# Source layout of the folded-norm statistics helper and of the hi/lo evacuation of the gated feed-forward activations

A Trainium2 kernel in raw Bass, reviewed for correctness before it was run.

## The reference

~~~python
import math
import jax, jax.numpy as jnp
from jax import lax
import numpy as np
D_MODEL = 1024
BATCH = 1
SEQ = 256
DEPTH = 1
CHUNK = 64
LEFT_CHUNKS = 8
BAND = LEFT_CHUNKS + 1
N_HEADS = 16
HEAD_DIM = 64
D_ATTN = N_HEADS * HEAD_DIM
MAX_REL = 128
D_RNN = D_MODEL
N_RG_BLOCKS = 16
RG_BLOCK = D_RNN // N_RG_BLOCKS
CONV_W = 4
RG_C = 8.0
D_FF = ((8 * D_MODEL // 3 + 255) // 256) * 256
IN_COLS = 3 * D_ATTN + 2 * D_RNN + 2 * D_MODEL
EPS = 1e-6
NEG_INF = -1e30
def rmsnorm(x, g):
    xf = x.astype(jnp.float32)
    var = jnp.mean(xf * xf, axis=-1, keepdims=True)
    return (xf * lax.rsqrt(var + EPS) * g.astype(jnp.float32)).astype(x.dtype)
def rel_bias_band(table):
    i = jnp.arange(CHUNK)[:, None]
    m = jnp.arange(BAND * CHUNK)[None, :]
    dist = i - m + LEFT_CHUNKS * CHUNK
    idx = jnp.clip(dist, -MAX_REL, MAX_REL) + MAX_REL
    return table[:, idx]
def chunked_band_attention(q, k, v, rel_table):
    B, S, _ = q.shape
    nc = S // CHUNK
    q = q.reshape(B, nc, CHUNK, N_HEADS, HEAD_DIM)
    k = k.reshape(B, nc, CHUNK, N_HEADS, HEAD_DIM)
    v = v.reshape(B, nc, CHUNK, N_HEADS, HEAD_DIM)
    pad = jnp.zeros((B, LEFT_CHUNKS, CHUNK, N_HEADS, HEAD_DIM), k.dtype)
    kp = jnp.concatenate([pad, k], axis=1)
    vp = jnp.concatenate([pad, v], axis=1)
    kb = jnp.concatenate([kp[:, j:j + nc] for j in range(BAND)], axis=2)
    vb = jnp.concatenate([vp[:, j:j + nc] for j in range(BAND)], axis=2)
    scale = 1.0 / math.sqrt(HEAD_DIM)
    s = jnp.einsum('bnqhd,bnkhd->bhnqk', q, kb).astype(jnp.float32) * scale
    s = s + rel_bias_band(rel_table).astype(jnp.float32)[None, :, None, :, :]
    key_chunk = jnp.arange(nc)[:, None] - LEFT_CHUNKS + (jnp.arange(BAND * CHUNK)[None, :] // CHUNK)
    valid = key_chunk >= 0
    s = jnp.where(valid[None, None, :, None, :], s, NEG_INF)
    p = jax.nn.softmax(s, axis=-1).astype(v.dtype)
    o = jnp.einsum('bhnqk,bnkhd->bnqhd', p, vb)
    return o.reshape(B, S, D_ATTN)
def causal_depthwise_conv(x, w, b):
    S = x.shape[1]
    xp = jnp.pad(x, ((0, 0), (CONV_W - 1, 0), (0, 0)))
    y = sum(xp[:, j:j + S] * w[j] for j in range(CONV_W))
    return y + b
def rg_lru(x, w_r, b_r, w_i, b_i, lam):
    B, S, D = x.shape
    xb = x.reshape(B, S, N_RG_BLOCKS, RG_BLOCK)
    r = jax.nn.sigmoid(jnp.einsum('bsnd,nde->bsne', xb, w_r).reshape(B, S, D) + b_r)
    i = jax.nn.sigmoid(jnp.einsum('bsnd,nde->bsne', xb, w_i).reshape(B, S, D) + b_i)
    log_a = -RG_C * r.astype(jnp.float32) * jax.nn.softplus(-lam.astype(jnp.float32))
    a = jnp.exp(log_a)
    mult = jnp.sqrt(-jnp.expm1(2.0 * log_a))
    bx = mult * (i * x).astype(jnp.float32)
    def combine(left, right):
        a1, b1 = left
        a2, b2 = right
        return a1 * a2, a2 * b1 + b2
    _, h = lax.associative_scan(combine, (a, bx), axis=1)
    return h.astype(x.dtype)
def first_inputs(seed: int = 0) -> dict:
    key = jax.random.key(seed)
    ks = jax.random.split(key, 20)
    L = DEPTH
    def nrm(k, shape, fan_in):
        return jax.random.normal(k, shape, jnp.float32) * (fan_in ** -0.5)
    x = jax.random.normal(ks[0], (BATCH, SEQ, D_MODEL), jnp.float32)
    norm_mix_g = 1.0 + 0.05 * jax.random.normal(ks[1], (L, D_MODEL), jnp.float32)
    w_in = nrm(ks[2], (L, D_MODEL, IN_COLS), D_MODEL)
    b_merge = 0.01 * jax.random.normal(ks[3], (L, 2 * D_MODEL), jnp.float32)
    rel_table = 0.5 * jax.random.normal(ks[4], (L, N_HEADS, 2 * MAX_REL + 1), jnp.float32)
    w_attn_out = nrm(ks[5], (L, D_ATTN, D_MODEL), D_ATTN)
    conv_w = nrm(ks[6], (L, CONV_W, D_RNN), CONV_W)
    conv_b = 0.01 * jax.random.normal(ks[7], (L, D_RNN), jnp.float32)
    w_rg_r = nrm(ks[8], (L, N_RG_BLOCKS, RG_BLOCK, RG_BLOCK), RG_BLOCK)
    b_rg_r = 0.01 * jax.random.normal(ks[9], (L, D_RNN), jnp.float32)
    w_rg_i = nrm(ks[10], (L, N_RG_BLOCKS, RG_BLOCK, RG_BLOCK), RG_BLOCK)
    b_rg_i = 0.01 * jax.random.normal(ks[11], (L, D_RNN), jnp.float32)
    u = jax.random.uniform(ks[12], (L, D_RNN), jnp.float32, 0.9, 0.999)
    a0 = u ** (1.0 / RG_C)
    rg_lambda = jnp.log(a0) - jnp.log1p(-a0)
    w_rnn_out = nrm(ks[13], (L, D_RNN, D_MODEL), D_RNN)
    w_o = nrm(ks[14], (L, D_MODEL, D_MODEL), D_MODEL)
    norm_ffn_g = 1.0 + 0.05 * jax.random.normal(ks[15], (L, D_MODEL), jnp.float32)
    w_ffn_in = nrm(ks[16], (L, D_MODEL, 2 * D_FF), D_MODEL)
    w_ffn_out = nrm(ks[17], (L, D_FF, D_MODEL), D_FF)
    final_norm_g = 1.0 + 0.05 * jax.random.normal(ks[18], (D_MODEL,), jnp.float32)
    return {"x": x, "norm_mix_g": norm_mix_g, "w_in": w_in, "b_merge": b_merge,
            "rel_table": rel_table, "w_attn_out": w_attn_out, "conv_w": conv_w,
            "conv_b": conv_b, "w_rg_r": w_rg_r, "b_rg_r": b_rg_r, "w_rg_i": w_rg_i,
            "b_rg_i": b_rg_i, "rg_lambda": rg_lambda, "w_rnn_out": w_rnn_out, "w_o": w_o,
            "norm_ffn_g": norm_ffn_g, "w_ffn_in": w_ffn_in, "w_ffn_out": w_ffn_out,
            "final_norm_g": final_norm_g}
def first_block(x, norm_mix_g, w_in, b_merge, rel_table, w_attn_out, conv_w, conv_b,
              w_rg_r, b_rg_r, w_rg_i, b_rg_i, rg_lambda, w_rnn_out, w_o,
              norm_ffn_g, w_ffn_in, w_ffn_out, final_norm_g):
    h = x
    splits = [D_ATTN, 2 * D_ATTN, 3 * D_ATTN, 3 * D_ATTN + D_RNN,
              3 * D_ATTN + 2 * D_RNN, 3 * D_ATTN + 2 * D_RNN + D_MODEL]
    for l in range(DEPTH):
        xn = rmsnorm(h, norm_mix_g[l])
        u = jnp.einsum('bsd,de->bse', xn, w_in[l])
        q, k, v, xr, gr, ga, gb = jnp.split(u, splits, axis=-1)
        ya = chunked_band_attention(q, k, v, rel_table[l]) @ w_attn_out[l]
        xc = causal_depthwise_conv(xr, conv_w[l], conv_b[l])
        hr = rg_lru(xc, w_rg_r[l], b_rg_r[l], w_rg_i[l], b_rg_i[l], rg_lambda[l])
        yb = (hr * jax.nn.gelu(gr)) @ w_rnn_out[l]
        gates = jax.nn.sigmoid(jnp.concatenate([ga, gb], axis=-1) + b_merge[l])
        g_a, g_b = jnp.split(gates, 2, axis=-1)
        h = h + (g_a * ya + g_b * yb) @ w_o[l]
        hn = rmsnorm(h, norm_ffn_g[l])
        gu = hn @ w_ffn_in[l]
        g, up = jnp.split(gu, 2, axis=-1)
        h = h + (jax.nn.silu(g) * up) @ w_ffn_out[l]
    return rmsnorm(h, final_norm_g)
DEPTH_2 = 2
N_A = DEPTH_2 // 2
N_B = DEPTH_2 - N_A
D_FF_2 = ((8 * D_MODEL // 3 + 127) // 128) * 128
FFN_RES_SCALE = 0.5
D_A = 2 * D_MODEL
CHUNK_2 = 128
SGU_GROUPS = 8
SGU_GROUP_DIM = D_A // SGU_GROUPS
SB_HEADS = 16
SB_HEAD_DIM = D_MODEL // SB_HEADS
SB_KV_HEADS = 4
SB_GROUP = SB_HEADS // SB_KV_HEADS
Q_BLOCK = 128
NORM_EPS = 1e-6
LN_EPS = 1e-5
def rms_norm(x, g):
    xf = x.astype(jnp.float32)
    y = xf * lax.rsqrt(jnp.mean(xf * xf, axis=-1, keepdims=True) + NORM_EPS)
    return (y * g.astype(jnp.float32)).astype(x.dtype)
def layer_norm(x, g, b):
    xf = x.astype(jnp.float32)
    mu = jnp.mean(xf, axis=-1, keepdims=True)
    xc = xf - mu
    var = jnp.mean(xc * xc, axis=-1, keepdims=True)
    y = xc * lax.rsqrt(var + LN_EPS) * g.astype(jnp.float32) + b.astype(jnp.float32)
    return y.astype(x.dtype)
def swiglu(h, w_in, w_out):
    gu = h @ w_in
    gate, up = jnp.split(gu, 2, axis=-1)
    return (jax.nn.silu(gate) * up) @ w_out
def chunked_sgu(h, w_in, ln_g, ln_b, w_s, b_s, w_out):
    B, S, _ = h.shape
    z = jax.nn.gelu(h @ w_in)
    u, v = jnp.split(z, 2, axis=-1)
    v = layer_norm(v, ln_g, ln_b)
    v = v.reshape(B, S // CHUNK_2, CHUNK_2, SGU_GROUPS, SGU_GROUP_DIM)
    causal = jnp.tril(jnp.ones((CHUNK_2, CHUNK_2), dtype=w_s.dtype))
    ws = w_s * causal[None]
    v = jnp.einsum('gts,bnsgc->bntgc', ws, v) + b_s.T[None, None, :, :, None]
    v = v.reshape(B, S, D_A)
    return (u * v) @ w_out
def stick_breaking_attention(q, k, v):
    B, S = q.shape[0], q.shape[1]
    nb = S // Q_BLOCK
    scale = 1.0 / math.sqrt(SB_HEAD_DIM)
    qf = (q.astype(jnp.float32) * scale).reshape(B, nb, Q_BLOCK, SB_KV_HEADS, SB_GROUP, SB_HEAD_DIM)
    qf = jnp.moveaxis(qf, 1, 0)
    kf = k.astype(jnp.float32)
    vf = v.astype(jnp.float32)
    key_pos = jnp.arange(S)
    def one_block(args):
        qb, bi = args
        q_pos = bi * Q_BLOCK + jnp.arange(Q_BLOCK)
        mask = key_pos[None, :] < q_pos[:, None]
        z = jnp.einsum('bqkgd,bskd->bkgqs', qb, kf)
        log_1m_beta = jnp.where(mask, jax.nn.log_sigmoid(-z), 0.0)
        rev = lax.cumsum(log_1m_beta, axis=4, reverse=True)
        excl = jnp.concatenate([rev[..., 1:], jnp.zeros_like(rev[..., :1])], axis=-1)
        a = jnp.where(mask, jnp.exp(jax.nn.log_sigmoid(z) + excl), 0.0)
        o = jnp.einsum('bkgqs,bskd->bqkgd', a, vf)
        return o.reshape(B, Q_BLOCK, SB_HEADS * SB_HEAD_DIM)
    o = lax.map(one_block, (qf, jnp.arange(nb)))
    o = jnp.moveaxis(o, 0, 1).reshape(B, S, SB_HEADS * SB_HEAD_DIM)
    return o.astype(q.dtype)
def second_inputs(seed: int = 0) -> dict:
    key = jax.random.key(seed)
    ks = jax.random.split(key, 20)
    f32 = jnp.float32
    nrm = lambda k, shape, fan_in: jax.random.normal(k, shape, f32) * (fan_in ** -0.5)
    gain = lambda k, shape: 1.0 + 0.02 * jax.random.normal(k, shape, f32)
    HD = SB_HEADS * SB_HEAD_DIM
    KVD = SB_KV_HEADS * SB_HEAD_DIM
    return {
        "x": jax.random.normal(ks[0], (BATCH, SEQ, D_MODEL), f32),
        "ffn_norm": gain(ks[1], (DEPTH_2, 2, D_MODEL)),
        "ffn_w_in": nrm(ks[2], (DEPTH_2, 2, D_MODEL, 2 * D_FF_2), D_MODEL),
        "ffn_w_out": nrm(ks[3], (DEPTH_2, 2, D_FF_2, D_MODEL), D_FF_2),
        "mix_norm": gain(ks[4], (DEPTH_2, D_MODEL)),
        "a_w_in": nrm(ks[5], (N_A, D_MODEL, 2 * D_A), D_MODEL),
        "a_ln_g": gain(ks[6], (N_A, D_A)),
        "a_ln_b": 0.02 * jax.random.normal(ks[7], (N_A, D_A), f32),
        "a_w_s": 0.5 * nrm(ks[8], (N_A, SGU_GROUPS, CHUNK_2, CHUNK_2), CHUNK_2),
        "a_b_s": gain(ks[9], (N_A, SGU_GROUPS, CHUNK_2)),
        "a_w_out": nrm(ks[10], (N_A, D_A, D_MODEL), D_A),
        "kv_norm": gain(ks[11], (D_MODEL,)),
        "w_kv": nrm(ks[12], (D_MODEL, 2 * KVD), D_MODEL),
        "b_w_q": nrm(ks[13], (N_B, D_MODEL, HD), D_MODEL),
        "b_w_o": nrm(ks[14], (N_B, HD, D_MODEL), HD),
        "final_norm": gain(ks[15], (D_MODEL,)),
    }
def second_block(x, ffn_norm, ffn_w_in, ffn_w_out, mix_norm, a_w_in, a_ln_g, a_ln_b, a_w_s,
              a_b_s, a_w_out, kv_norm, w_kv, b_w_q, b_w_o, final_norm):
    B, S, _ = x.shape
    k_shared = None
    v_shared = None
    for i in range(DEPTH_2):
        if i == N_A:
            kv = rms_norm(x, kv_norm) @ w_kv
            k_flat, v_flat = jnp.split(kv, 2, axis=-1)
            k_shared = k_flat.reshape(B, S, SB_KV_HEADS, SB_HEAD_DIM)
            v_shared = v_flat.reshape(B, S, SB_KV_HEADS, SB_HEAD_DIM)
        x = x + FFN_RES_SCALE * swiglu(rms_norm(x, ffn_norm[i, 0]), ffn_w_in[i, 0], ffn_w_out[i, 0])
        h = rms_norm(x, mix_norm[i])
        if i < N_A:
            x = x + chunked_sgu(h, a_w_in[i], a_ln_g[i], a_ln_b[i], a_w_s[i], a_b_s[i], a_w_out[i])
        else:
            j = i - N_A
            q = (h @ b_w_q[j]).reshape(B, S, SB_HEADS, SB_HEAD_DIM)
            x = x + stick_breaking_attention(q, k_shared, v_shared) @ b_w_o[j]
        x = x + FFN_RES_SCALE * swiglu(rms_norm(x, ffn_norm[i, 1]), ffn_w_in[i, 1], ffn_w_out[i, 1])
    return rms_norm(x, final_norm)
def setup_inputs(seed=0):
    out = dict(first_inputs(seed))
    for name, value in second_inputs(seed + 1).items():
        if name != "x":
            out[name + "_2"] = value
    return out
def reference(
    x, norm_mix_g, w_in, b_merge, rel_table, w_attn_out, conv_w, conv_b, w_rg_r, b_rg_r, w_rg_i,
    b_rg_i, rg_lambda, w_rnn_out, w_o, norm_ffn_g, w_ffn_in, w_ffn_out, final_norm_g,
    ffn_norm_2, ffn_w_in_2, ffn_w_out_2, mix_norm_2, a_w_in_2, a_ln_g_2, a_ln_b_2, a_w_s_2,
    a_b_s_2, a_w_out_2, kv_norm_2, w_kv_2, b_w_q_2, b_w_o_2, final_norm_2,
):
    x = first_block(
        x, norm_mix_g, w_in, b_merge, rel_table, w_attn_out, conv_w, conv_b, w_rg_r, b_rg_r,
        w_rg_i, b_rg_i, rg_lambda, w_rnn_out, w_o, norm_ffn_g, w_ffn_in, w_ffn_out,
        final_norm_g,
    )
    return second_block(
        x, ffn_norm_2, ffn_w_in_2, ffn_w_out_2, mix_norm_2, a_w_in_2, a_ln_g_2, a_ln_b_2,
        a_w_s_2, a_b_s_2, a_w_out_2, kv_norm_2, w_kv_2, b_w_q_2, b_w_o_2, final_norm_2,
    )
_drawn_inputs = setup_inputs
def setup_inputs(seed=0):
    import zlib
    import numpy as np
    out = dict(_drawn_inputs(seed))
    spreads = {}
    factors = {'b_merge': 25.842,
     'conv_b': 3.2,
     'b_rg_r': 45.292,
     'b_rg_i': 30.01,
     'ffn_norm_2': 3.855,
     'mix_norm_2': 3.931,
     'a_ln_g_2': 32.289,
     'a_ln_b_2': 32.185,
     'a_b_s_2': 4.838,
     'kv_norm_2': 19.639,
     'final_norm_2': 8.295}
    for name, (base, spread) in spreads.items():
        noise = np.random.default_rng([zlib.crc32(name.encode()), seed]).standard_normal(out[name].shape)
        drawn = base * np.exp(spread * noise) if base else spread * noise
        out[name] = __import__('jax').numpy.asarray(drawn.astype(out[name].dtype))
    for name, factor in factors.items():
        out[name] = (out[name] * factor).astype(out[name].dtype)
    return out
~~~

## The kernel before

This version passed the check below.

Parts that the change does not touch are left out, as marked.

~~~python
from contextlib import ExitStack
import concourse.bass as bass
from concourse import mybir
F32 = mybir.dt.float32
F32R = mybir.dt.float32r
ALU = mybir.AluOpType
ACT = mybir.ActivationFunctionType
AX = mybir.AxisListType.X
P = 128
D = 1024
S = 256
NH = S // P
KD = D // P
DFF = 2816
GW = 256
NJ = DFF // GW
HEADS = 16
HD = 64
EPS = 1e-6
LN_EPS = 1e-5
NEG = -1e30
TAB = 384
DA = 2 * D
NG = 8
NKV = 4
GRP = HEADS // NKV
RING = 3
CH = 2048
C_IN = 0
C_AO = C_IN + 28
C_RO = C_AO + 4
C_WO = C_RO + 4
C_F0 = C_WO + 4
C_F1 = C_F0 + 3 * NJ
C_AI = C_F1 + 3 * NJ
C_AW = C_AI + 16
C_F2 = C_AW + 8
C_F3 = C_F2 + 3 * NJ
C_KV = C_F3 + 2
C_Q = C_F3 + 3 * NJ + 2
C_BO = C_Q + 4
C_F4 = C_BO + 4
N_CHUNKS = C_F4 + 3 * NJ
SLABS = [("v", 0), ("xr", 0), ("xr", 1), ("q", 0), ("k", 0), ("q", 1), ("k", 1), ("v", 1),
         ("gr", 0), ("gr", 1), ("ga", 0), ("ga", 1), ("gb", 0), ("gb", 1)]
COL0 = {"q": 0, "k": D, "v": 2 * D, "xr": 3 * D, "gr": 4 * D, "ga": 5 * D, "gb": 6 * D}
FM_SLABS = ("q", "k", "xr", "gr")
HEAD0 = 11
GATE0 = 5
N_IN, N_F0, N_END1, N_F1, N_AI, N_F2, N_F3, N_Q, N_F4, N_END2 = range(10)
N_NORMS = 10
U_MERGE, U_WO, U_F0, U_F1, U_AW, U_F2, U_F3, U_BO, U_F4 = range(-1, 8)
T_IN, T_MERGE, T_F0, T_F1, T_AI, T_F2, T_F3, T_Q, T_F4 = range(9)
G_IN, G_F0, G_F1, G_AI, G_F2, G_KV, G_F3, G_Q, G_F4, G_END1 = range(P, P + 80, 8)
def build(nc, d, out):
    ctx = ExitStack()
    with ctx:
        def sb(name, shape, dt=F32):
            return ctx.enter_context(nc.sbuf_tensor(name, shape, dt))
        def sem(name):
            return ctx.enter_context(nc.semaphore(name))
        ps = ctx.enter_context(nc.psum_tensor("ps", [P, 8, 512], F32))
# ... lines 63 to 65 left out
        X = sb("X", [P, NH, D])
        xn = sb("xn", [P, NH, D])
        xT_hi = sb("xT_hi", [P, KD, S], F32R)
        xT_lo = sb("xT_lo", [P, KD, S], F32R)
        oT_hi = sb("oT_hi", [P, KD, S], F32R)
        oT_lo = sb("oT_lo", [P, KD, S], F32R)
        ident = sb("ident", [P, P])
        ones = sb("ones", [P, P])
# ... lines 74 to 80 left out
        R = sb("R", [P, S])
# ... lines 82 to 86 left out
        rstd = sb("rstd", [P, 2 * N_NORMS])
        nf = sb("nf", [P, 4])
        minus_half = sb("minus_half", [P, 1])
        row_b = sb("row_b", [P, D])
# ... lines 91 to 132 left out
        skew = nc.dram_tensor("skew", (HEADS, P * TAB), F32, kind="Internal").ap()
# ... lines 134 to 196 left out
        s_hT = sem("s_hT")
        s_hhi = sem("s_hhi")
        s_hlo = sem("s_hlo")
        s_ln = sem("s_ln")
# ... lines 201 to 215 left out
        s_k = sem("s_k")
        s_v = sem("s_v")
        s_q = sem("s_q")
        s_z = sem("s_z")
        s_ab = sem("s_ab")
        s_ze = sem("s_ze")
        s_zl = sem("s_zl")
        s_zsp = sem("s_zsp")
        s_zls = sem("s_zls")
        s_zm = sem("s_zm")
        s_ex = sem("s_ex")
        s_zd = sem("s_zd")
        s_za = sem("s_za")
        s_zam = sem("s_zam")
        s_zo = sem("s_zo")
        s_zhi = sem("s_zhi")
        s_zlo = sem("s_zlo")
        def acc(h, base=0):
            return ps[:, base + 2 * h:base + 2 * h + 2, :].rearrange("p b n -> p (b n)")
        def slab_banks(s):
            return 4 + 2 * (s % 2)
        def f32(ap):
            return ap.bitcast(F32)
        def gain(g, k):
            return g_f1[:, k:k + 1] if g == G_F1 else cols[:, g + k:g + k + 1]
        def chunk_gain(c):
            for c0, n, g in ((C_IN, 28, G_IN), (C_AI, 16, G_AI), (C_KV, 2, G_KV), (C_Q, 4, G_Q)):
                if c0 <= c < c0 + n:
                    return g, 4 * ((c - c0) % 2)
            for c0, g in ((C_F0, G_F0), (C_F1, G_F1), (C_F2, G_F2), (C_F3, G_F3), (C_F4, G_F4)):
                if c in (c0, c0 + 1):
                    return g, 4 * (c - c0)
                c0 += 2 if c0 == C_F3 else 0
                if c in (c0 + 2, c0 + 3):
                    return g, 4 * (c - c0 - 2)
                if c0 + 5 <= c < c0 + 3 * NJ - 1 and (c - c0 - 5) % 3 < 2:
                    return g, 4 * ((c - c0 - 5) % 3)
            return None
        block = ctx.enter_context(nc.Block())
        @block.sync
        def _(sp):
            def load(c, slot):
                sp.dma_start(raw[:, slot, :], d["stream"][c, :, :]).then_inc(s_raw[slot], 16)
            for h in range(NH):
                sp.dma_start(X[:, h, :], d["x"][h * P:(h + 1) * P, :]).then_inc(s_x[h], 16)
                if h == 0:
                    sp.dma_start(rows[:, :, :], d["params"].rearrange("(a r) n -> r a n", a=2)
                                 ).then_inc(s_par, 16)
            for c in range(RING):
                load(c, c)
            with sp.Fori(0, N_CHUNKS // RING - 1) as i:
                for slot in range(RING):
                    sp.wait_ge(s_lo, i * RING + (slot + 1))
                    sp.dma_start(raw[:, slot, :], d["stream"][bass.ds(i * RING + (RING + slot), 1), :, :]
                                 .rearrange("o p n -> p (o n)")).then_inc(s_raw[slot], 16)
            for c in range(N_CHUNKS // RING * RING, N_CHUNKS):
                sp.wait_ge(s_lo, c - RING + 1)
                load(c, c % RING)
            for h in range(NH):
                sp.wait_ge(s_xn, XN_END + h + 1)
                sp.dma_start(out[h * P:(h + 1) * P, :], xn[:, h, :]).then_inc(s_out, 16)
            sp.wait_ge(s_out, 32)
        @block.gpsimd
        def _(pool):
            def norm(n):
                for h in range(NH):
                    i = 2 * n + h
                    pool.wait_ge(s_sq, i + 1)
                    pool.tensor_scalar(var[:, i:i + 1], ss[:, i:i + 1], 1.0 / D, EPS,
                                       ALU.mult, ALU.add).then_inc(s_var, 1)
                    pool.wait_ge(s_var, i + 1)
                    pool.tensor_tensor(rstd[:, i:i + 1], var[:, i:i + 1], minus_half[:, :],
                                       ALU.pow).then_inc(s_rstd, 1)
            def norm_f1():
                for h in range(NH):
                    i, j, a, b = 2 * N_F1 + h, 2 * N_END1 + h, nf[:, 2 * h:2 * h + 1], nf[:, 2 * h + 1:2 * h + 2]
                    r = rstd[:, j:j + 1]
                    pool.wait_ge(s_rstd, j + 1)
                    pool.tensor_tensor(a, r, r, ALU.mult).then_inc(s_nf, 1)
                    pool.wait_ge(s_nf, 3 * h + 1)
                    pool.wait_ge(s_sq, i + 1)
                    pool.tensor_tensor(b, a, ss[:, i:i + 1], ALU.mult).then_inc(s_nf, 1)
                    pool.wait_ge(s_nf, 3 * h + 2)
                    pool.tensor_scalar(var[:, i:i + 1], b, 1.0 / D, EPS,
                                       ALU.mult, ALU.add).then_inc(s_var, 1)
                    pool.wait_ge(s_var, i + 1)
                    pool.tensor_tensor(a, var[:, i:i + 1], minus_half[:, :],
                                       ALU.pow).then_inc(s_nf, 1)
                    pool.wait_ge(s_nf, 3 * h + 3)
                    pool.tensor_tensor(rstd[:, i:i + 1], a, r, ALU.mult).then_inc(s_rstd, 1)
            def all_rows(dst, src):
                n = dst.shape[1]
                return pool.dma_start(dst, src.rearrange("(o n) -> o n", o=1).broadcast_to([P, n]))
            pool.memset(minus_half[:, :], -0.5).then_inc(s_const, 1)
            pool.memset(ident[:, :], 0.0).then_inc(s_const, 1)
            pool.wait_ge(s_const, 2)
            pool.affine_select(out=ident[:, :], in_=ident[:, :], compare_op=ALU.not_equal, fill=1.0,
                               base=0, pattern=[[-1, P]], channel_multiplier=1).then_inc(s_const, 1)
            pool.memset(ones[:, :], 1.0).then_inc(s_const, 1)
            norm(N_IN)
            pool.wait_ge(s_const, 4)
            pool.affine_select(out=later[:, :], in_=ones[:, :], compare_op=ALU.is_gt, fill=0.0,
                               base=0, pattern=[[-1, P]], channel_multiplier=1).then_inc(s_const, 1)
            pool.affine_select(out=before[:, :], in_=ones[:, :], compare_op=ALU.is_gt, fill=0.0,
                               base=0, pattern=[[1, P]], channel_multiplier=-1).then_inc(s_const, 1)
            pool.memset(mem[:, 15776:15776 + 2048], 0.0).then_inc(s_z0, 1)
            pool.memset(xrp[:, :, 0:3], 0.0).then_inc(s_z0, 1)
            pool.wait_ge(s_z0, 2)
            for g, name in enumerate(("w_rg_r", "w_rg_i")):
                src = d[name].rearrange("(t b) i o -> b i t o", b=2)
                for b in range(2):
                    pool.dma_start(w_bd[b * HD:(b + 1) * HD, g, :, b * HD:(b + 1) * HD],
                                   src[b]).then_inc(s_wbd, 16)
            def merge_bias(s):
                all_rows(row_b[:, (s % 2) * 512:(s % 2 + 1) * 512],
                         d["b_merge"][(s - 10) * 512:(s - 9) * 512]).then_inc(s_bm[s % 2], 16)
            merge_bias(10)
            merge_bias(11)
            def copies(i):
                pool.dma_start(skew[i].rearrange("(q n) -> q n", n=TAB),
                               d["rel_rev"][i:i + 1, :].broadcast_to([P, TAB])
                               ).then_inc(s_skew[i % 3], 16)
            for i in range(3):
                copies(i)
            for i in range(HEADS):
                if i >= 3:
                    pool.wait_ge(s_sb, i - 2)
                slot = bias_t[:, i % 3, :]
                pool.wait_ge(s_skew[i % 3], 16 * (i // 3 + 1))
                for off, c0, n in ((128, 0, 128), (0, 128, 256)):
                    src = skew[i, 0:P * (TAB - 1)].rearrange(
                        "(q n) -> q n", n=TAB - 1)[:, P - 1 + off:P - 1 + off + n]
                    pool.dma_start(slot[:, c0:c0 + n], src).then_inc(s_bias[i % 3], 16)
                pool.wait_ge(s_bias[i % 3], 32 * (i // 3 + 1))
                pool.memset(bias_t[0:64, i % 3, 64:128], NEG)
                pool.memset(bias_t[0:64, i % 3, 320:384], NEG).then_inc(s_mask, 1)
                if i + 3 < HEADS:
                    copies(i + 3)
            for s in (12, 13):
                pool.wait_ge(s_bsum, 2 * (s - 11))
                merge_bias(s)
            pool.wait_ge(s_bsum, 8)
            all_rows(row_b[:, :], d["final_norm_g"]).then_inc(s_g1, 16)
            norm(N_F0)
            pool.wait_ge(s_xup, 4 * U_WO + 4)
            all_rows(ln_g, d["a_ln_g_2"]).then_inc(s_ln, 16)
            all_rows(ln_b, d["a_ln_b_2"]).then_inc(s_ln, 16)
            pool.dma_start(ws_r, d["a_w_s_2"].rearrange("g t s -> t g s")).then_inc(s_ws, 16)
            pool.wait_ge(s_ws, 16)
            pool.affine_select(out=ws_r, in_=ws_r, compare_op=ALU.is_ge, fill=0.0, base=0,
                               pattern=[[0, NG], [-1, P]], channel_multiplier=1).then_inc(s_wsm, 1)
            norm(N_END1)
            norm_f1()
            pool.wait_ge(s_xg, 2)
# ... lines 370 to 402 left out
        def _(pe):
# ... lines 404 to 409 left out
            ALL = slice(None)
            XT = (xT_hi, xT_lo)
            OT = (oT_hi, oT_lo)
# ... lines 413 to 734 left out
            BLOCKS = ((0, 0), (0, 1), (1, 1))
# ... lines 736 to 764 left out
                    pe.wait_ge(s_zlo, 1)
                rows_ = slice(HD * (j % 2), HD * (j % 2) + HD)
                v = [v_b[:, h, j * HD:(j + 1) * HD] for h in range(NH)]
                a_ = z_a[:, j % 2, :, :]
                pe.matmul(ps[rows_, 6, :], v[0], a_[:, 0, :], start=True, stop=True)
                pe.matmul(ps[rows_, 7, :], v[0], a_[:, 1, :], start=True, stop=False)
                pe.matmul(ps[rows_, 7, :], v[1], a_[:, 2, :], start=False, stop=True).then_inc(s_zo, 1)
            turn_x(U_F3, 1)
            for s in range(2):
                for a in range(2):
                    split(C_Q + 2 * s + a)
                    fm_cols(C_Q + 2 * s + a, a, slab_banks(s), T_Q if s == 0 else None,
                            (lambda: logits(a)) if s == 1 else None)
                    if (s, a) == (0, 0):
                        token_scale(1)
            for j in range(NKV):
                sums(j)
                if j + 2 < NKV:
                    logits(j + 2)
                if j == 1:
                    pe.wait_ge(s_q, 4)
                if j >= 1:
                    weigh(j - 1)
            def b_out(n):
                split(C_BO + n)
                pe.wait_ge(s_zlo, n // 2 + 1)
                if n < 3:
                    tm_rows(C_BO + n, OT, 2 * n, 0, n == 0, False)
                else:
                    last_rows(C_BO + 3, OT, 6, U_BO)
            pe.wait_ge(s_zls, 3 * NKV)
            pe.wait_ge(s_zd, 3 * NKV)
            b_out(0)
            weigh(NKV - 1)
            for n in range(1, 4):
                b_out(n)
            feed_forward(4, C_F4, U_BO, T_F4, U_F4)
        @block.scalar
        def _(act):
            def hi_parts(slot, gains=None):
                if gains is None:
                    act.activation(w_hi[:, slot, :], raw[:, slot, :], ACT.Copy).then_inc(s_hi, 1)
                    return
                for k in range(4):
                    piece = slice(512 * k, 512 * k + 512)
                    m = act.activation(w_hi[:, slot, piece], raw[:, slot, piece], ACT.Copy,
                                       scale=gain(gains[0], gains[1] + k))
                m.then_inc(s_hi, 1)
            def hi(c):
                if c >= N_CHUNKS:
                    return
                act.wait_ge(s_raw[c % RING], 16 * (c // RING + 1))
                if c >= RING:
                    act.wait_ge(s_mm, 2 * (c - RING) + 2)
                hi_parts(c % RING, chunk_gain(c))
            def squares(n, h):
                act.activation(xn[:, h, :], X[:, h, :], ACT.Square,
                               accum_out=ss[:, 2 * n + h:2 * n + h + 1]).then_inc(s_sq, 1)
            def turned(t, h):
                for g in range(2):
                    act.wait_ge(s_turn, 4 * t + 2 * h + g + 1)
                    b = TURN_BASE[t] + 2 * h + g
                    act.activation(xT_hi[:, 4 * g:4 * g + 4, h * P:(h + 1) * P],
                                   ps[:, b, :].rearrange("p (k n) -> p k n", k=4),
                                   ACT.Copy).then_inc(s_xhi, 1)
            def boundary(t, n, u):
                for h in range(NH):
                    turned(t, h)
                    act.wait_ge(s_xup, 4 * u + 2 * h + 2)
                    act.wait_ge(s_sq, 2 * n)
                    squares(n, h)
            def feed_forward(f, c0, n, after_first=None):
                j0 = f * NJ
                def h_hi(j, t0=0):
                    act.wait_ge(s_hT, j + 1)
                    act.activation(oT_hi[:, t0:t0 + 2, :], ps[:, 6, :].rearrange("p (t s) -> p t s", t=2),
                                   ACT.Copy).then_inc(s_hhi, 1)
                def gate(c, j, banks=4):
                    for h in range(NH):
                        act.wait_ge(s_mm, c * 2 + (h + 1))
                        i = 2 * n + h
                        act.activation(silu[:, h, :], ps[:, banks + h, 0:GW], ACT.Silu,
                                       scale=rstd[:, i:i + 1]).then_inc(s_silu, 1)
                def next_hi(m, i, gains=None):
                    slot = (c0 + m) % RING
                    act.wait_ge(s_raw[slot], i * 16 + 16 * ((c0 + m + RING) // RING + 1))
                    act.wait_ge(s_mm, i * 6 + (2 * (c0 + m) + 2))
                    hi_parts(slot, gains)
                hi(c0 + 3)
                act.wait_ge(s_rstd, 2 * n + 2)
                gate(c0 + 1, j0, 6)
                hi(c0 + 4)
                if after_first is not None:
                    after_first()
                    c0 += 2
                h_hi(j0)
                hi(c0 + 5)
                gate(c0 + 3, j0 + 1)
                hi(c0 + 6)
                hi(c0 + 7)
                g = chunk_gain(c0 + 5)[0]
                with act.Fori(0, NJ - 3) as i:
                    h_hi(i + (j0 + 1))
                    next_hi(5, i, (g, 0))
                    gate(i * 3 + (c0 + 6), i + (j0 + 2))
                    next_hi(6, i, (g, 4))
                    next_hi(7, i)
                e = c0 + 3 * NJ - 1
                j = j0 + NJ - 1
                h_hi(j - 1)
                hi(e)
                gate(e - 2, j)
                hi(e + 1)
                h_hi(j, 2)
                hi(e + 2)
            act.preload_act_table_set("exp_and_others")
            for h in range(NH):
                act.wait_ge(s_x[h], 16)
                squares(N_IN, h)
            turned(T_IN, 0)
            act.wait_ge(s_parc, 1)
            act.wait_ge(s_raw[0], 16)
            for k in range(4):
                piece = slice(512 * k, 512 * k + 512)
                act.activation(w_hi[:, 0, piece], raw[:, 0, piece], ACT.Copy,
                               scale=gain(G_IN, k)).then_inc(s_hi0 if k < 3 else s_hi, 1)
            turned(T_IN, 1)
            hi(1)
            act.wait_ge(s_sp, 1)
            act.activation(spt[:, 1, :], spt[:, 0, :], ACT.Exp, scale=-1.0).then_inc(s_spe, 1)
            def band_exp(i):
                act.wait_ge(s_max, 2 * i + 2)
                for h, (c0, n) in enumerate(((0, P), (P, S))):
                    act.activation(sbuf_s[:, i % 2, c0:c0 + n], sbuf_s[:, i % 2, c0:c0 + n], ACT.Exp,
                                   bias=stat[:, i % 2, h:h + 1],
                                   accum_out=stat[:, i % 2, 2 + h:3 + h]).then_inc(s_exp, 1)
            def copy_p(i):
                act.wait_ge(s_pt, i + 1)
                act.activation(pT[:, i % 2, :], ps[:, i % 2, 0:384], ACT.Copy).then_inc(s_ptc, 1)
            def o_hi(t):
                act.wait_ge(s_pv, 2 * t + 2)
                act.activation(oT_hi[:, t, :], ps[:, 3, 0:S],
                               ACT.Copy).then_inc(s_ohi, 1)
            def gate_functions(t):
                act.wait_ge(s_gt, t + 1)
                if t == 0:
                    act.wait_ge(s_sp, SP_DONE)
                if t >= 1:
                    act.wait_ge(s_rd, 3 * t)
                for g in range(2):
                    act.activation(rg_t[:, g, :], ps[:, 2, g * S:(g + 1) * S], ACT.Tanh, scale=0.5,
                                   bias=half_b[:, 8 * g + t:8 * g + t + 1]).then_inc(s_ra, 1)
# ... lines 917 to 921 left out
            for c in range(28):
# ... lines 923 to 932 left out
                if c % 2:
# ... lines 934 to 936 left out
                    for h in range(NH):
# ... lines 938 to 944 left out
                        if kind == "xr":
                            act.wait_ge(s_z0, 2)
                            act.activation(xrp[:, 4 * n + 2 * h:4 * n + 2 * h + 2, 3:3 + S],
                                           src.rearrange("p (t s) -> p t s", t=2),
                                           ACT.Copy).then_inc(s_slab, 1)
                            continue
                        if kind == "gr":
# ... lines 952 to 954 left out
                        else:
                            dst = qk[:, 2 * n + (kind == "k"), h * 512:(h + 1) * 512]
                        fn = ACT.Gelu_apprx_tanh if kind == "gr" else ACT.Copy
                        act.activation(dst, src, fn).then_inc(s_slab, 1)
            o_hi(KD - 1)
# ... lines 960 to 962 left out
            for n in range(4):
                if n == 0:
                    hi(C_AO + n + RING)
                    act.wait_ge(s_mm, 2 * C_AO)
                    for h in range(2):
                        act.wait_ge(s_y, h + 1)
                        act.activation(xT_hi[:, 4 * h:4 * h + 4, :], xc[:, 4 * h:4 * h + 4, :],
                                       ACT.Copy).then_inc(s_yhi, 1)
                else:
                    hi(C_AO + n + RING)
# ... lines 973 to 982 left out
            feed_forward(0, C_F0, N_F0)
            boundary(T_F1, N_END1, U_F0)
            hi(C_F1 + 2)
            for h in range(NH):
                act.wait_ge(s_xg, h + 1)
                act.wait_ge(s_sq, 2 * N_F1)
                squares(N_F1, h)
            feed_forward(1, C_F1, N_F1)
            boundary(T_AI, N_AI, U_F1)
            hi(C_AI + 2)
            def uv_hi(g):
                act.wait_ge(s_uvT, g + 1)
                if g >= 2:
                    act.wait_ge(s_mm, 2 * (C_AW + g - 2) + 2)
                act.activation(oT_hi[:, 2 * (g % 2):2 * (g % 2) + 2, :],
                               ps[:, 6 + g % 2, :].rearrange("p (t s) -> p t s", t=2),
                               ACT.Copy).then_inc(s_uhi, 1)
            for s in range(8):
                for a in range(2):
# ... lines 1002 to 1012 left out
                    if (s, a) == (2, 0):
                        act.wait_ge(s_wsT, 1)
                        act.activation(ws_t, ps[:, 0:2, :].rearrange("p b (g s) -> p (b g) s", s=P),
                                       ACT.Copy).then_inc(s_wsc, 1)
                    hi(c + RING)
                    if (s, a) == (7, 0):
# ... lines 1019 to 1025 left out
            def copy_R(n):
                act.wait_ge(s_R, n + 1)
                act.activation(R[:, :], ps[:, 0, 0:S], ACT.Copy).then_inc(s_Rc, 1)
            def values():
                copy_R(0)
                hi(C_KV + RING)
                act.wait_ge(s_mm, 2 * (C_KV + 1) + 2)
                for h in range(NH):
                    i = 2 * N_F3 + h
                    act.activation(v_b[:, h, :], ps[:, 5, h * 256:(h + 1) * 256], ACT.Copy,
                                   scale=rstd[:, i:i + 1]).then_inc(s_v, 1)
                hi(C_KV + 1 + RING)
# ... lines 1038 to 1065 left out
            def z_hi(m):
                act.wait_ge(s_zo, 2 * m + 2)
                act.activation(oT_hi[:, 4 * m:4 * m + 4, :].rearrange("p g (h t) -> p h g t", h=NH),
                               ps[:, 6:8, :].rearrange("p h (g t) -> p h g t", g=GRP),
                               ACT.Copy).then_inc(s_zhi, 1)
            hi(C_Q + 4)
            z_magnitude(0)
# ... lines 1073 to 1076 left out
            z_magnitude(2)
            weights(0)
            log_part(2)
            z_magnitude(3)
            weights(1)
            log_part(3)
            weights(2)
            z_hi(0)
            hi(C_Q + 6)
            weights(3)
            hi(C_BO + RING)
            z_hi(1)
            for n in range(1, 3):
                hi(C_BO + n + RING)
            boundary(T_F4, N_F4, U_BO)
            hi(C_F4 + 2)
            feed_forward(4, C_F4, N_F4)
            for h in range(NH):
                act.wait_ge(s_xup, 4 * U_F4 + 2 * h + 2)
                act.wait_ge(s_sq, 2 * N_END2)
                squares(N_END2, h)
        @block.vector
        def _(dve):
            def lo_parts(slot, gains=None, k0=0, k1=4):
                if gains is None:
                    piece = slice(512 * k0, 512 * k1)
                    m = dve.tensor_tensor(w_lo[:, slot, piece], raw[:, slot, piece],
                                          f32(w_hi[:, slot, piece]), ALU.subtract)
                else:
                    for k in range(k0, k1):
                        piece = slice(512 * k, 512 * k + 512)
                        m = dve.scalar_tensor_tensor(out=w_lo[:, slot, piece], in0=raw[:, slot, piece],
                                                     scalar=gain(gains[0], gains[1] + k),
                                                     in1=f32(w_hi[:, slot, piece]),
                                                     op0=ALU.mult, op1=ALU.subtract)
                if k1 == 4:
                    m.then_inc(s_lo, 1)
            def lo(c, k0=0, k1=4):
                if c >= N_CHUNKS:
                    return
                dve.wait_ge(s_hi, c + 1)
                lo_parts(c % RING, chunk_gain(c), k0, k1)
            def turned(t, h):
                for g in range(2):
                    dve.wait_ge(s_xhi, 4 * t + 2 * h + g + 1)
                    x = (slice(None), slice(4 * g, 4 * g + 4), slice(h * P, (h + 1) * P))
                    b = TURN_BASE[t] + 2 * h + g
                    dve.tensor_tensor(xT_lo[x], ps[:, b, :].rearrange("p (k n) -> p k n", k=4),
                                      f32(xT_hi[x]), ALU.subtract).then_inc(s_xlo, 1)
            def computed(c, u, h, n):
                if n == 0:
                    dve.wait_ge(s_half, 2 * (u - U_MERGE) + h + 1)
                else:
                    dve.wait_ge(s_mm, 2 * c + h + 1)
            def update(c, u, scale, h):
                for n in range(2):
                    computed(c, u, h, n)
                    x = X[:, h, n * 512:(n + 1) * 512]
                    dve.scalar_tensor_tensor(out=x, in0=ps[:, 2 * h + n, :], scalar=scale, in1=x,
                                             op0=ALU.mult, op1=ALU.add).then_inc(s_xup, 1)
            def boundary(e, u, scale, t, change=None):
                for h in range(NH):
                    if change is None:
                        update(e, u, scale, h)
                    else:
                        change(h)
                    if t != T_Q:
                        lo(e + 2, 2 * h, 2 * h + 2)
                    turned(t, h)
                if t == T_Q:
                    lo(e + 2)
            def feed_forward(f, c0, n, after_first=None, extra=None):
                j0 = f * NJ
                def h_lo(j, t0=0):
                    dve.wait_ge(s_hhi, j + 1)
                    dve.tensor_tensor(oT_lo[:, t0:t0 + 2, :], ps[:, 6, :].rearrange("p (t s) -> p t s", t=2),
                                      f32(oT_hi[:, t0:t0 + 2, :]), ALU.subtract).then_inc(s_hlo, 1)
                def gated(j, banks=4):
                    for h in range(NH):
                        dve.wait_ge(s_silu, j * 2 + (h + 1))
                        i = 2 * n + h
                        dve.scalar_tensor_tensor(out=h_tm[:, h, :], in0=ps[:, banks + h, GW:2 * GW],
                                                 scalar=rstd[:, i:i + 1], in1=silu[:, h, :],
                                                 op0=ALU.mult, op1=ALU.mult).then_inc(s_h, 1)
                def next_lo(m, i, gains=None):
                    slot = (c0 + m) % RING
                    dve.wait_ge(s_hi, i * 3 + (c0 + m + RING + 1))
                    lo_parts(slot, gains)
                lo(c0 + 3)
                if extra is not None:
                    extra()
                gated(j0, 6)
                lo(c0 + 4)
                if after_first is not None:
                    after_first()
                    c0 += 2
                h_lo(j0)
                lo(c0 + 5)
                gated(j0 + 1)
                lo(c0 + 6)
                lo(c0 + 7)
                g = chunk_gain(c0 + 5)[0]
                with dve.Fori(0, NJ - 3) as i:
                    h_lo(i + (j0 + 1))
                    next_lo(5, i, (g, 0))
                    gated(i + (j0 + 2))
                    next_lo(6, i, (g, 4))
                    next_lo(7, i)
                e = c0 + 3 * NJ - 1
                j = j0 + NJ - 1
                h_lo(j - 1)
                lo(e)
                gated(j)
                lo(e + 1, 0, 1)
                h_lo(j, 2)
                lo(e + 1, 1, 4)
            def diag_rstd(n, m):
                if m:
                    dve.wait_ge(s_R, m)
                dve.wait_ge(s_rstd, 2 * n + 2)
                for h in range(NH):
                    i = 2 * n + h
                    dve.tensor_scalar(diag_r[:, h * P:(h + 1) * P], ident[:, :], rstd[:, i:i + 1],
                                      None, ALU.mult).then_inc(s_diag, 1)
            dve.wait_ge(s_parT, 1)
            dve.tensor_copy(cols[:, :], ps[:, 7, 0:2 * P]).then_inc(s_parc, 1)
            for h in range(NH):
                i = 2 * N_IN + h
                dve.wait_ge(s_rstd, i + 1)
                for n in range(2):
                    cols_ = slice(n * 512, (n + 1) * 512)
                    dve.tensor_scalar(xn[:, h, cols_], X[:, h, cols_], rstd[:, i:i + 1], None,
                                      ALU.mult).then_inc(s_xn, 1)
            turned(T_IN, 0)
            for k in range(4):
                piece = slice(512 * k, 512 * k + 512)
                dve.wait_ge(*((s_hi0, k + 1) if k < 3 else (s_hi, 1)))
                dve.scalar_tensor_tensor(out=w_lo[:, 0, piece], in0=raw[:, 0, piece],
                                         scalar=gain(G_IN, k), in1=f32(w_hi[:, 0, piece]),
                                         op0=ALU.mult, op1=ALU.subtract
                                         ).then_inc(s_lo0 if k < 3 else s_lo, 1)
            turned(T_IN, 1)
            lo(1)
            dve.tensor_tensor(g_f1[:, :], cols[:, G_F1:G_F1 + KD], cols[:, G_END1:G_END1 + KD],
                              ALU.mult).then_inc(s_gf, 1)
            dve.wait_ge(s_parc, 1)
            lam = par[:, 56:64]
            neg, e, den, r, r2, t_ = (spt[:, i, :] for i in range(6))
            dve.scalar_tensor_tensor(out=neg, in0=lam, scalar=-1.0, in1=lam, op0=ALU.mult,
                                     op1=ALU.max).then_inc(s_sp, 1)
            steps = [1]
# ... lines 1228 to 1267 left out
            def o_lo(t):
                dve.wait_ge(s_ohi, t + 1)
                dve.tensor_tensor(oT_lo[:, t, :], ps[:, 3, 0:S],
                                  f32(oT_hi[:, t, :]), ALU.subtract).then_inc(s_olo, 1)
            def convolve(t):
                dve.wait_ge(s_slab, SLAB_AT["xr", t // 4])
# ... lines 1274 to 1366 left out
            for h in range(NH):
                dve.wait_ge(s_sq, 2 * N_END1 + h + 1)
                dve.tensor_tensor(X[:, h, :], X[:, h, :], row_b[:, :], ALU.mult).then_inc(s_xg, 1)
            lo(C_F1 + 2)
            def finish_end1():
                for h in range(NH):
                    dve.wait_ge(s_sq, 2 * N_F1 + h + 1)
                    i = 2 * N_END1 + h
                    dve.wait_ge(s_rstd, i + 1)
                    dve.tensor_scalar(X[:, h, :], X[:, h, :], rstd[:, i:i + 1], None,
                                      ALU.mult).then_inc(s_xg, 1)
            feed_forward(1, C_F1, N_F1, None, finish_end1)
            dve.wait_ge(s_xg, 4)
            boundary(C_AI - 1, U_F1, 0.5, T_AI)
# ... lines 1381 to 1392 left out
            def uv_lo(g):
                dve.wait_ge(s_uhi, g + 1)
                t = (slice(None), slice(2 * (g % 2), 2 * (g % 2) + 2), slice(None))
                dve.tensor_tensor(oT_lo[t], ps[:, 6 + g % 2, :].rearrange("p (t s) -> p t s", t=2),
                                  f32(oT_hi[t]), ALU.subtract).then_inc(s_ulo, 1)
            for s in range(8):
                if s == 7:
# ... lines 1400 to 1476 left out
            def z_lo(m):
                dve.wait_ge(s_zhi, m + 1)
                for h in range(NH):
                    t = (slice(None), slice(4 * m, 4 * m + 4), slice(h * P, (h + 1) * P))
                    ins = dve.tensor_tensor(oT_lo[t], ps[:, 6 + h, :].rearrange("p (g t) -> p g t", g=GRP),
                                            f32(oT_hi[t]), ALU.subtract)
                ins.then_inc(s_zlo, 1)
            queries(0)
# ... lines 1485 to 1513 left out
SP_DONE = 19
XN_END = 8
AI_BANKS = (4, 6, 4, 6, 4, 6, 0, 2)
AI_FREE = (0, 0, 2, 4, 6, 8, 4, 4)
SLAB_AT = {s: 2 * (n + 1) for n, s in enumerate(SLABS)}
TURN_BASE = (0, 4, 0, 0, 0, 0, 0, 0, 0)
_INS = ["x", "stream", "params", "b_merge", "rel_rev", "w_rg_r", "w_rg_i", "final_norm_g",
        "a_ln_g_2", "a_ln_b_2", "a_w_s_2", "final_norm_2"]
_ONE_LAYER = ("norm_mix_g", "w_in", "b_merge", "rel_table", "w_attn_out", "conv_w", "conv_b",
# ... lines 1523 to 1566 left out
def kernel(**inputs):
# ... lines 1568 to 1588 left out
    for name in _INS:
        a = _np.ascontiguousarray(arrays[name])
        feed[f"in_{name}"] = a
        d[name] = nc.dram_tensor(f"in_{name}", a.shape, _mybir.dt.from_np(a.dtype),
                                 kind="ExternalInput").ap()
    out = nc.dram_tensor("out_0", (S, D), F32, kind="ExternalOutput").ap()
# ... lines 1595 to 1598 left out
~~~

## The change

The edit rewraps long source lines in three helpers. `norm_f1` on GpSimd gets its index and scratch-column bindings in two assignments instead of one. `h_hi` on ScalarE and `h_lo` on VectorE get their operands spread over lines differently. Engines, operands, waits and increments are meant to stay as they were.

~~~diff
--- before.py
+++ after.py
@@ -287,9 +287,10 @@
                     pool.tensor_tensor(rstd[:, i:i + 1], var[:, i:i + 1], minus_half[:, :],
                                        ALU.pow).then_inc(s_rstd, 1)
             def norm_f1():
                 for h in range(NH):
-                    i, j, a, b = 2 * N_F1 + h, 2 * N_END1 + h, nf[:, 2 * h:2 * h + 1], nf[:, 2 * h + 1:2 * h + 2]
+                    i, j = 2 * N_F1 + h, 2 * N_END1 + h
+                    a, b = nf[:, 2 * h:2 * h + 1], nf[:, 2 * h + 1:2 * h + 2]
                     r = rstd[:, j:j + 1]
                     pool.wait_ge(s_rstd, j + 1)
                     pool.tensor_tensor(a, r, r, ALU.mult).then_inc(s_nf, 1)
                     pool.wait_ge(s_nf, 3 * h + 1)
@@ -836,10 +837,10 @@
             def feed_forward(f, c0, n, after_first=None):
                 j0 = f * NJ
                 def h_hi(j, t0=0):
                     act.wait_ge(s_hT, j + 1)
-                    act.activation(oT_hi[:, t0:t0 + 2, :], ps[:, 6, :].rearrange("p (t s) -> p t s", t=2),
-                                   ACT.Copy).then_inc(s_hhi, 1)
+                    act.activation(oT_hi[:, t0:t0 + 2, :],
+                                   ps[:, 6, :].rearrange("p (t s) -> p t s", t=2), ACT.Copy).then_inc(s_hhi, 1)
                 def gate(c, j, banks=4):
                     for h in range(NH):
                         act.wait_ge(s_mm, c * 2 + (h + 1))
                         i = 2 * n + h
@@ -1148,9 +1149,10 @@
             def feed_forward(f, c0, n, after_first=None, extra=None):
                 j0 = f * NJ
                 def h_lo(j, t0=0):
                     dve.wait_ge(s_hhi, j + 1)
-                    dve.tensor_tensor(oT_lo[:, t0:t0 + 2, :], ps[:, 6, :].rearrange("p (t s) -> p t s", t=2),
+                    dve.tensor_tensor(oT_lo[:, t0:t0 + 2, :],
+                                      ps[:, 6, :].rearrange("p (t s) -> p t s", t=2),
                                       f32(oT_hi[:, t0:t0 + 2, :]), ALU.subtract).then_inc(s_hlo, 1)
                 def gated(j, banks=4):
                     for h in range(NH):
                         dve.wait_ge(s_silu, j * 2 + (h + 1))
~~~

## The check

The check is the build for the chip, then a run in the instruction-level simulator with its race detector on. The run must end, and the outputs must be finite and agree with the reference within bounds. The ways it can end:

A. it passes
B. a data race: two accesses to the same memory (SBUF, PSUM or DRAM) that nothing orders, a PSUM bank conflict among them
C. a semaphore race: a wait that different increments can meet, or an increment or clear that is not ordered with a wait and can change what the wait sees
D. deadlock or hang: instructions wait on each other for ever, whether the build finds the cycle, the simulator stops, or the run times out
E. NaN or inf turns up in an output or on the way
F. wrong values: finite, but they differ from the reference by more than the check allows
G. a read of memory that was never written or still holds another tile's data, or an access out of bounds
H. the build refuses the kernel: no space, an operand or instruction that the hardware rules do not allow, or a check of the builder such as low-precision accumulation
I. the chip stops the program with an error

## The review, before the run

The prior version passed, so the question is whether any emitted instruction, operand, wait or increment differs. Each hunk is traced below as the builder executes it.

**`norm_f1` (GpSimd).** The four-way tuple becomes `i, j = 2 * N_F1 + h, 2 * N_END1 + h` and `a, b = nf[:, 2 * h:2 * h + 1], nf[:, 2 * h + 1:2 * h + 2]`.
- The right-hand sides use only `h`, so evaluation order cannot matter, and no name is rebound between the two lines.
- `nf` is `[P, 4]`. For h=0 the columns are 0 and 1, and for h=1 they are 2 and 3. All are in bounds and disjoint between trips.
- With N_F1=3 and N_END1=2, i is 6, 7 and j is 4, 5.
- `wait_ge(s_rstd, j + 1)` asks for 5, then 6. The norms N_IN, N_F0 and N_END1 on the same engine supply six increments, so both are met.
- `s_nf` rises three times per trip, and the waits are 3h+1, 3h+2 and 3h+3. The second write of `a` (the `pow`) comes after the wait on `s_var`. That increment follows the wait of 3h+2, so `b` has already finished reading the old `a`.
- `s_var` has six earlier increments, so `wait_ge(s_var, i + 1)` at 7 and 8 matches this helper's own two.
- `s_sq` at 7 and 8 is reached by `squares(N_F1, h)`.

**`h_hi` (ScalarE).** The call still passes `oT_hi[:, t0:t0 + 2, :]`, the rearranged bank 6 and `ACT.Copy` positionally in that order, followed by `.then_inc(s_hhi, 1)`. The parentheses close before `.then_inc`.
- Shapes: 512 columns split as t=2 by s=256, matching a `[P, 2, 256]` destination.
- Count per feed-forward: one call for `j0`, eight in `Fori(0, NJ - 3)`, one for `j - 1` and one for `j` with t0=2. That is 11 = NJ, so `s_hhi` stays aligned with `j + 1` over all five layers.
- The wait `act.wait_ge(s_hT, j + 1)` is untouched, including its use with a loop register.

**`h_lo` (VectorE).** `dve.tensor_tensor` receives the same output, the same PSUM input, the same `f32(oT_hi[...])` view and `ALU.subtract`.
- `dve.wait_ge(s_hhi, j + 1)` still orders its bank 6 read after ScalarE's, so the two engines do not meet in that bank.
- It also orders the `oT_hi` write before this read.
- Its call sites mirror ScalarE's 11 per layer, including `h_lo(j, 2)`, so `s_hlo` counts are unchanged.
- Only one tensor input is in PSUM, which the PSUM page of the Trainium skill requires of a VectorE instruction.

**Python-level risks.** The new lines in `norm_f1` sit at the loop body's indentation, and `r = rstd[:, j:j + 1]` follows once `j` is bound. The continuation lines in the other two hunks are inside open parentheses. No closure captures a renamed variable, and no argument was dropped, duplicated or reordered.

**Reuse, initialisation and numerics.** No buffer, slot, bank or start/stop flag is touched. `oT_hi` and `oT_lo` use the same halves (0:2 and, for the last slab, 2:4). The fp32r hi/lo split sees the same operations in the same order. No read becomes earlier and no write later.

The place that deserves the least trust is `norm_f1`, the only hunk that alters statements rather than line breaks. Its bindings work out identical with the numbers above. What remains is the chance that the check behaves differently on the same instruction streams, which is small.

Chances: A 97%, B 0.7%, C 0.4%, D 0.4%, E 0.2%, F 0.6%, G 0.2%, H 0.4%, I 0.1%.

Forecast: A.

## The result

The version passed the check.

## Which parts matter

Each of these was run through the same check:

- the change without its part at lines 291 to 291 (from `i, j, a, b = 2 * N_F1 + h, 2 * N_END1 + h, nf[:, 2 * h:2 * h + 1], nf[`) of the kernel before: passed the check
- the change without its part at lines 840 to 841 (from `act.activation(oT_hi[:, t0:t0 + 2, :], ps[:, 6, :].rearrange("p (t s) `) of the kernel before: passed the check
- the change without its part at lines 1152 to 1152 (from `dve.tensor_tensor(oT_lo[:, t0:t0 + 2, :], ps[:, 6, :].rearrange("p (t `) of the kernel before: passed the check

## Why

The change rewraps lines. It emits the same calls with the same operands in the same order, on GpSimd, ScalarE and VectorE. The version before passed, the full change passed, and the change without any one of its three parts passed. So no part leans on another, and none is needed for the pass. That the emitted streams are identical follows from reading the Python; no comparison of built programs is shown.

**`norm_f1` on GpSimd.** The tuple of four becomes `i, j = 2 * N_F1 + h, 2 * N_END1 + h` and a second line for `a, b`. The right-hand sides read only `h`, `nf` and constants, so the split cannot change a value. With N_F1 = 3 and N_END1 = 2, trip h=0 has i=6, j=4 and trip h=1 has i=7, j=5. `pool.wait_ge(s_rstd, j + 1)` asks for 5 and 6, and the three calls of `norm` before it give six increments. `s_nf` takes three increments per trip against waits of 3h+1, 3h+2 and 3h+3.

Two slips in these bindings are worth tracing (both not run).
- With `i` and `j` exchanged, the first wait would ask for `s_rstd` at 7. Among the lines printed, the seventh increment is the last instruction of that same trip, later in code order on the same engine. GpSimd would wait at the top of the trip for an increment placed below it.
- With `h` dropped from the slices of `nf`, trip 1 would write the `a` that trip 0's last multiply reads. Trip 1's first wait, for 6, is already met before that multiply finishes and raises the count to 7. No semaphore wait would order the write after the read; that would be left to the order of instructions on GpSimd itself.

Exchanging the two columns of one trip should be harmless (not run), since they are distinct scratch columns that no printed line outside the helper uses.

**`h_hi` on ScalarE.** The new lines lie inside one open parenthesis. The call still takes `oT_hi[:, t0:t0 + 2, :]`, the two-by-256 view of bank 6 and `ACT.Copy`, and the increment still hangs on its result. Per layer there is one call for `j0`, eight in the loop over `NJ - 3`, one for `j - 1` and one for `j`: eleven, which equals NJ. A lost `.then_inc(s_hhi, 1)` would leave VectorE's `dve.wait_ge(s_hhi, j + 1)` unmet (not run).

**`h_lo` on VectorE.** Output, PSUM input, `f32(oT_hi[:, t0:t0 + 2, :])` and `ALU.subtract` keep their places. The wait on `s_hhi` orders its read of bank 6 and of `oT_hi` after ScalarE's activation for the same slab. Exchanging the two inputs would have negated the low part, so that the two parts sum to a value off by twice the low part; whether the check's bounds would catch that is not shown (not run).

**What is not settled.** The TensorE lines that raise `s_hT` and consume `oT_hi` and `oT_lo` are left out above. How bank 6 is protected from one slab to the next is therefore carried by the passing runs and by those lines being untouched, not by a line that can be quoted.

## On a chip

No run on a chip is shown. The PSUM page of the Trainium skill says that two engines in the same bank and quadrant at once raise an error there, and the ordering against this in the printed code is the semaphore waits, which the edit leaves as they were.

## The review in hindsight

The forecast was right. The deciding step was comparing operands and attached increments hunk by hunk: "no name is rebound between the two lines" for `norm_f1`, and "The parentheses close before `.then_inc`" for `h_hi`. The counts of six `s_rstd` and `s_var` increments and of eleven `h_hi` calls per layer agree with the code.

One statement reached further than its line. "so the two engines do not meet in that bank" was drawn from `dve.wait_ge(s_hhi, j + 1)`. That wait orders VectorE's read of a slab after ScalarE's read of it; it does not hold back ScalarE's read for the next slab. ScalarE's read for the next slab is gated by `act.wait_ge(s_hT, j + 1)` with the next `j`, and the engine that raises `s_hT` is among the lines left out. The conclusion did not depend on it, because neither wait was changed.

Naming `norm_f1` as the place of least trust was sensible: it is the only hunk that alters statements. The run without that part passed as well.

## What to carry to other kernels

For a rewrap of source lines, compare each call's operands, their order and the increment attached to it. Then check that split assignments use no name bound in between. Leaving out each part in turn, with every version passing, shows that no single part is needed for the pass; it does not by itself show that the emitted programs are identical. Where a per-trip index picks scratch columns, check that it survives the edit, since a wait whose count is already met does not order this trip's write after the earlier trip's last read.
